# A change to a kernel

A Trainium2 kernel in Tile. Each change is traced through the code before it is run; then its result is given, and at the end why.

## The inputs

From the reference program:

~~~python
D_MODEL = 1024
BATCH = 1
SEQ = 256
DEPTH = 2
DEC_BATCH = 1
DEC_SEQ = 256
PAST_LEN = 128
N_META = 16
GRID_W = 64
BLOCK = 128
PAD = BLOCK - N_META
RET_HEADS = 4
RET_QK_DIM = 128
RET_V_DIM = 256
ATT_HEADS = 8
ATT_KV_HEADS = 2
ATT_HEAD_DIM = 128
D_FF = ((8 * D_MODEL + 3 * 256 - 1) // (3 * 256)) * 256
ROPE_BASE = 10000.0
NORM_EPS = 1e-6
RET_QK_W = RET_HEADS * RET_QK_DIM
RET_V_W = RET_HEADS * RET_V_DIM
ATT_Q_W = ATT_HEADS * ATT_HEAD_DIM
ATT_KV_W = ATT_KV_HEADS * ATT_HEAD_DIM
IN_SPLITS = (RET_QK_W, RET_QK_W, RET_V_W, RET_V_W, ATT_Q_W, ATT_KV_W, ATT_KV_W, D_MODEL, D_MODEL)
IN_WIDTH = RET_QK_W * 2 + RET_V_W * 2 + ATT_Q_W + ATT_KV_W * 2 + D_MODEL * 2
kernel_name = "hybrid_retention_gqa_encoder"
_drawn_inputs = setup_inputs
def setup_inputs(seed: int = 0) -> dict:
    key = jax.random.key(seed)
    ks = jax.random.split(key, 20)
    nrm = jax.random.normal
    base_decay = 5.0 + jnp.arange(RET_HEADS, dtype=jnp.float32)
    return {
        'x_prompt': nrm(ks[0], (BATCH, SEQ, D_MODEL), jnp.float32),
        'x_sample': nrm(ks[1], (DEC_BATCH, DEC_SEQ, D_MODEL), jnp.float32),
        'meta_tokens': nrm(ks[2], (N_META, D_MODEL), jnp.float32),
        'norm_mix': 1.0 + 0.02 * nrm(ks[3], (DEPTH, D_MODEL), jnp.float32),
        'w_in': nrm(ks[4], (DEPTH, D_MODEL, IN_WIDTH), jnp.float32) * D_MODEL ** -0.5,
        'ret_decay': base_decay[None, None, :] + 0.1 * nrm(ks[5], (DEPTH, 2, RET_HEADS), jnp.float32),
        'q_norm': 1.0 + 0.02 * nrm(ks[6], (DEPTH, ATT_HEAD_DIM), jnp.float32),
        'k_norm': 1.0 + 0.02 * nrm(ks[7], (DEPTH, ATT_HEAD_DIM), jnp.float32),
        'w_ret_o': nrm(ks[8], (DEPTH, RET_V_W, D_MODEL), jnp.float32) * RET_V_W ** -0.5,
        'w_att_o': nrm(ks[9], (DEPTH, ATT_Q_W, D_MODEL), jnp.float32) * ATT_Q_W ** -0.5,
        'w_out': nrm(ks[10], (DEPTH, D_MODEL, D_MODEL), jnp.float32) * D_MODEL ** -0.5,
        'norm_ffn': 1.0 + 0.02 * nrm(ks[11], (DEPTH, D_MODEL), jnp.float32),
        'w_ffn_in': nrm(ks[12], (DEPTH, D_MODEL, 2 * D_FF), jnp.float32) * D_MODEL ** -0.5,
        'w_ffn_out': nrm(ks[13], (DEPTH, D_FF, D_MODEL), jnp.float32) * D_FF ** -0.5,
        'norm_final': 1.0 + 0.02 * nrm(ks[14], (D_MODEL,), jnp.float32),
    }
def setup_inputs(seed=0):
    import zlib
    import numpy as np
    out = dict(_drawn_inputs(seed))
    spreads = {}
    factors = {'norm_mix': 2.756, 'q_norm': 8.0, 'k_norm': 8.0, 'norm_ffn': 2.759, 'norm_final': 2.874}
    for name, (base, spread) in spreads.items():
        noise = np.random.default_rng([zlib.crc32(name.encode()), seed]).standard_normal(out[name].shape)
        drawn = base * np.exp(spread * noise) if base else spread * noise
        out[name] = __import__('jax').numpy.asarray(drawn.astype(out[name].dtype))
    for name, factor in factors.items():
        out[name] = (out[name] * factor).astype(out[name].dtype)
    return out
~~~

## The kernel

This version passes the check below. Parts that the changes do not touch are left out, as marked.

~~~python
import math
from contextlib import ExitStack
import numpy as np
import concourse.bass as bass
import concourse.tile as tile
from concourse import mybir
from concourse.masks import make_identity
F32 = mybir.dt.float32
F16 = mybir.dt.float16
I32 = mybir.dt.int32
F32R = mybir.dt.float32r
AF = mybir.ActivationFunctionType
# ... lines 13 to 15 left out
DRAM = bass.MemoryType.DRAM
P = 128
D = 1024
KT = 8
S = 256
M = 16
N = S + M
DEPTH = 2
DFF = 2816
NF = DFF // P
EPS = 1e-6
# ... lines 27 to 35 stand in the diff
    W_IN[_n] = (W_IN[_n], _c)
W_IN = {k: o for k, (o, _) in W_IN.items()}
NCST = (2 * DEPTH + 1) * KT + 2 * DEPTH + DEPTH * 8
KCH = ((16, 128, 0), (144, 128, 1))
def tables():
    f = np.float32
    lin = np.arange(64, dtype=f) * (f(1) / f(63))
# ... lines 43 to 48 left out
    rows = np.concatenate([zeros, np.repeat(np.arange(S // 64, dtype=f), 64)])
# ... lines 50 to 56 left out
    tab = [np.concatenate([c, c]), np.concatenate([s, -s])]
    cr, sr = cs(rowa)
    cc, sc = cs(cola)
    tab += [np.concatenate([cr, cr, cc, cc]), np.concatenate([-sr, sr, -sc, sc])]
    rope = np.ascontiguousarray(np.stack(tab, axis=1))
    w = np.arange(DW, dtype=f)[None, :] - f(144) - np.arange(P, dtype=f)[:, None]
    rel = np.ascontiguousarray(np.stack([np.maximum(w, 0), np.maximum(-w, 0)], axis=1))
    return rope.astype(f), rel.astype(np.float16)
def hybrid_kernel(tc, ctx, a, y_dram):
    nc = tc.nc
    V, A, T, G = nc.vector, nc.scalar, nc.tensor, nc.gpsimd
# ... lines 68 to 74 stand in the diff
    psa = ctx.enter_context(tc.tile_pool(name="psa", bufs=6 - NLIN, space=PSUM))
    dpool = ctx.enter_context(tc.tile_pool(name="dpool", bufs=1, space=DRAM))
    def f32(t):
        return t.bitcast(F32)
    def lin(name="lin"):
        return psl.tile([P, 512], F32, tag="lin", name=name)
# ... lines 81 to 112 stand in the diff
    turn = {"v": 0, "p": 0, "m": 0}
    def nxt(kind, ring):
        turn[kind] += 1
        return ring[(turn[kind] - 1) % len(ring)]
    lg = const.tile([P, DEPTH * 8], F32, name="lg")
    def decays():
        A.activation(lg, dec, AF.Exp, scale=-math.log(2.0))
        V.tensor_scalar(lg, lg, -1.0, 1.0, ALU.mult, ALU.add)
        A.activation(lg, lg, AF.Ln)
    def unit_ap(key):
        l, kind, j = key
# ... lines 124 to 131 left out
        if kind == "fu":
            return a["w_ffn_in"][l, NF + j], KT
        if kind[:2] == "fo":
            f0, f1 = GROUPS[int(kind[2:])]
            return a["w_ffn_out"][l, j][:, f0:f1], f1 - f0
        return a["w_in"][l, W_IN[kind] + j], KT
    wq, wready = [], {}
    def prefetch(n):
# ... lines 140 to 181 stand in the diff
            nb = 9
            V.transpose(b[:, S:], ps[:, :32])
        y = rsqrt(b[:, :nb * 32].rearrange("p (b j) -> p b j", j=32)[:, :, 0], n, c)
        if c0 == 0:
            V.transpose(r[:, :32], y[:, 8:9].to_broadcast([P, 32]))
# ... lines 187 to 215 stand in the diff
            f(*args)
    def L(key, s, post):
        prog.append((key, s, post))
    def do(f, *args):
        prog.append((None, f, args))
    def layer(l):
        first = l == 0
        q0 = 0 if first else M
        st = {}
        def m0(s, c0=0):
            return M if first and s else c0
# ... lines 227 to 266 stand in the diff
                else:
                    st[kind, "meta"] = q
            st[kind, s] = q
            if kind == "rq":
                later(DR, ret_s, s, hr)
        def val1(ps, key):
            vt = tmpt("vt")
# ... lines 274 to 277 left out
        def val2(key):
            vt = st.pop(("vt", key))
            pt = att("vps")
            for c, w, i in KCH:
                T.transpose(pt[:, i * P:(i + 1) * P], vt[:, c:c + w], ident)
            v = E["wk"].tile([P, 2, 2, P], F32R, tag="v", name="v", bufs=E["nv"])
            split(v[:, 0], v[:, 1], pt[:, :2 * P].rearrange("p (c d) -> p c d", c=2))
            if first and key[2]:
                v80 = st.pop(("v80", key[:2]))
            else:
                T.transpose(pt[:M, 2 * P:3 * P], vt[:, :M], ident)
                v80 = nxt("v", v80s)
                mp = pt[:M, 2 * P:3 * P]
                A.copy(v80[0:16], mp)
                A.copy(v80[64:80], mp)
                V.tensor_tensor(v80[32:48], mp, f32(v80)[0:16], ALU.subtract)
                st["v80", key[:2]] = v80
# ... lines 295 to 305 stand in the diff
            T.matmul(out, lq[:, 0, c:c + w], r[:, 0, r0:r1], start=True, stop=False)
            T.matmul(out, lq[:, 0, c:c + w], r[:, 1, r0:r1], start=False, stop=False)
            T.matmul(out, lq[:, 1, c:c + w], r[:, 0, r0:r1], start=False, stop=True)
        def att_k1(ps, g, s):
# ... lines 310 to 359 stand in the diff
            V.scalar_tensor_tensor(nb, mx, -1.0, r, ALU.mult, ALU.mult)
            ps = []
            for i in range(m):
                p = tmpt("p")
                A.activation(p[:rows], sc[:, i], AF.Exp, scale=r[:, i:i + 1], bias=nb[:, i:i + 1],
                             accum_out=sm[:, i:i + 1])
                ps.append(p)
            V.reciprocal(rs, sm)
            for i in range(m):
# ... lines 369 to 390 stand in the diff
            A.copy(p80[0:16, M:], tp[:M, :S])
            A.copy(p80[32:48, M:], tp[:M, :S])
            V.tensor_tensor(p80[64:80, M:], tp[:M, :S], f32(p80)[0:16, M:], ALU.subtract)
            st["pt", s, hq] = (pt, p80)
            later(DO, att_o, s, hq)
# ... lines 396 to 402 stand in the diff
                ss = att("mss")
                T.matmul(ss[:64, 0:1], E["sqm", g], ones[:, :1], start=True, stop=True)
                st["mr", g] = rsqrt(ss[:64, 0:1], P, QSC, rows=64)
            r = st["mr", g]
            sc = pss.tile([P, 2, 512], F32, tag="sc", name="msc")[:64, :1, :N]
            qk_mm(sc[:, 0], E["qm", g], 0, 64, st["k", g, s], 0, N)
            st["mp", s, g] = softmax(sc, 1, 64, r)[0]
            later(DT, meta_t, s, g)
        def meta_t(s, g):
            p = st.pop(("mp", s, g))
            tp = att("mtp")
# ... lines 414 to 416 left out
            ptm = E["wk"].tile([P, 2, 2, 64], F32R, tag="ptm", name="ptm", bufs=1)
            split(ptm[:, 0], ptm[:, 1], tp[:, :P].rearrange("p (c d) -> p c d", c=2))
            p80 = nxt("m", pm80s)
# ... lines 420 to 422 left out
            st["mpt", s, g] = (ptm, p80)
            later(DO, meta_o, s, g)
        def meta_o(s, g):
            ptm, p80 = st.pop(("mpt", s, g))
            po = att("mpo")
            pv(po, *st["v", ("a", g, s)], ptm, p80, 0, 64)
            for j in range(4):
# ... lines 430 to 475 stand in the diff
            A.copy(p80[32:48, q0:], t[:M, q0:])
            V.tensor_tensor(p80[64:80, q0:], t[:M, q0:], f32(p80)[0:16, q0:], ALU.subtract)
            st["rpt", s] = (pt, p80)
        def ret_o1(s, hr):
            pt, p80 = st.pop(("rpt", s))
# ... lines 481 to 487 stand in the diff
                V.tensor_tensor(g, g, po[:, q0:N], ALU.mult)
            V.tensor_tensor(sqs[0], sqs[0], sqs[1], ALU.add)
            later(DN, ret_o2, s, hr, sqs[0])
        def ret_o2(s, hr, sq):
            r = colsum([sq], q0, 2 * P, 0.5)
# ... lines 493 to 507 stand in the diff
                if first:
                    nc.gpsimd.dma_start(E["h"][s], a["x"][s])
                else:
# ... lines 511 to 529 stand in the diff
                later(1, norm_apply, s, DEPTH + l, q0)
        def open_ffn():
            E["cm"].close()
            E["c1"] = ExitStack()
            E["wk"] = E["c1"].enter_context(tc.tile_pool(name=f"wkf{l}", bufs=1))
            E["xh"], E["xl"] = grid("xh", F32R), grid("xl", F32R)
        def open_group(gi):
            n = GROUPS[gi][1] - GROUPS[gi][0]
            pool, tg = ((act, "o"), (E["wk"], "g"))[gi % 2]
            E["g", gi] = grid(tg + "h", F32R, pool=pool, n=n), grid(tg + "l", F32R, pool=pool, n=n)
        def fin_fa(ps, s, f):
            st["fa", s, f] = ps
# ... lines 542 to 565 stand in the diff
        X = lambda: (E["xh"], E["xl"])
        O = lambda: (E["oh"], E["ol"])
# ... lines 568 to 692 stand in the diff
        else:
# ... lines 694 to 701 stand in the diff
def kernel(**inputs):
    import concourse.bacc as bacc
    from concourse.bass_utils import run_bass_kernel_spmd
    v = {k: np.asarray(x) for k, x in inputs.items()}
    def units(w):
        l, k, n = w.shape
# ... lines 708 to 710 left out
    rope, rel = tables()
    x = np.stack([np.concatenate([v["meta_tokens"], v[n][0]]) for n in ("x_prompt", "x_sample")])
    host = {
# ... lines 714 to 719 left out
        "rel": rel,
    }
    for name in ("w_in", "w_ret_o", "w_att_o", "w_out", "w_ffn_in", "w_ffn_out"):
        host[name] = units(v[name])
    nc = bacc.Bacc("TRN2", target_bir_lowering=False, num_devices=1)
    arrays, aps = {}, {}
# ... lines 726 to 734 stand in the diff
~~~

## The check

Each version is built for the chip and then run in the instruction-level simulator with its race detector on. The run must end, and the outputs must be finite and agree with the reference within bounds. A version can fail by a data race, a semaphore race, a deadlock, NaN or inf, wrong values, a read of memory that it has not written, or a refusal by the build. The simulator fills memory that was never written with NaN and refuses most reads of bytes that still belong to an earlier tile. Tile gives a tile its slot at its first write; tiles of one tag take their slots in the order in which the code first writes them, while other ready work may be reordered; a deadlock over slots is found when the kernel is built.

## Change 1, to the kernel above

~~~diff
--- before.py
+++ after.py
@@ -27,9 +27,13 @@
 QSC = 128.0 ** -0.5
 GROUPS = ((0, 8), (8, 15), (15, 22))
 DW = 16 + 128 + 272
-NST, NW, AHEAD, NTMP, NLIN, NQK = 2, 4, 2, 8, 3, 8
+BOTH, WARM, NSOLO = 2, 14, (4, 2)
+NST, NK = 3, 4
+NWK = ((8, 0, 5), (4, 2, 5))
+NAO = ((2, 0, 2), (2, 2, 2), (2, 0, 2), (2, 2, 0))
+NW, AHEAD, NTMP, NLIN = 4, 2, ((8, 0), (4, 4)), 3
 DV, DS, DT, DO, DR, DN = 1, 3, 3, 2, 2, 1
-FQ = ((2, 2), (2, 2), (2, 2), (2, 1), (1, 2), (1, 1), (1, 1))
+FQ = ((2, 2), (2, 2), (2, 2), (2, 2), (1, 2), (1, 2), (1, 1), (1, 1))
 W_IN = {}
 for _n, _c in (("rq", 4), ("rk", 4), ("rv", 8), ("rg", 8), ("aq", 8), ("ak", 2), ("av", 2), ("gr", 8), ("ga", 8)):
     W_IN[_n] = sum(c for _, c in W_IN.values())
@@ -68,7 +72,7 @@
     const = ctx.enter_context(tc.tile_pool(name="const", bufs=1))
     act = ctx.enter_context(tc.tile_pool(name="act", bufs=1))
     wts = ctx.enter_context(tc.tile_pool(name="wts", bufs=1))
-    tmp = ctx.enter_context(tc.tile_pool(name="tmp", bufs=NTMP))
+    rows = ctx.enter_context(tc.tile_pool(name="rows", bufs=1))
     sml = ctx.enter_context(tc.tile_pool(name="sml", bufs=24))
     psl = ctx.enter_context(tc.tile_pool(name="psl", bufs=NLIN, space=PSUM))
     pss = ctx.enter_context(tc.tile_pool(name="pss", bufs=1, space=PSUM))
@@ -81,32 +85,47 @@
     def att(name="att"):
         return psa.tile([P, 512], F32, tag="att", name=name)
     def tmpt(name):
-        return tmp.tile([P, N], F32, tag="t", name=name)
+        return E["tmp"].tile([P, N], F32, tag="t", name=name, bufs=E["nt"][0])
     def small(name, w=1):
         return sml.tile([P, w], F32, tag="s", name=name)
     def grid(tag, dtype, pool=act, n=KT):
-        return [pool.tile([P, n, N], dtype, tag=f"{tag}{s}", name=f"{tag}{s}") for s in range(2)]
+        t = pool.tile([P, n, 2, N], dtype, tag=tag, name=tag)
+        return [t[:, :, 0], t[:, :, 1], t[:, :, :, M:]]
+    def at(g, s, j, c0):
+        return g[s][:, j] if s == BOTH else g[s][:, j, c0:]
+    def of(ps, s, c0):
+        return ps.rearrange("p (s n) -> p s n", s=2) if s == BOTH else ps[:, c0:N]
+    def scratch(name, s, c0):
+        if s == BOTH:
+            return E["tmp"].tile([P, 2, S], F32, tag="t2", name=name, bufs=E["nt"][1])
+        return tmpt(name)[:, c0:]
+    def tab(i, s, c0, q=slice(None)):
+        if s == BOTH:
+            t = rope[q, i, M:].unsqueeze(1)
+            return t.to_broadcast([t.shape[0], 2, S])
+        return rope[q, i, c0:]
     E = {"h": grid("f", F32)}
+    def open_tmp(l):
+        if l:
+            E["ct"].close()
+        E["ct"], E["nt"] = ExitStack(), NTMP[l]
+        E["tmp"] = E["ct"].enter_context(tc.tile_pool(name=f"tmp{l}", bufs=1))
+    open_tmp(0)
     cst = const.tile([P, NCST], F32, name="cst")
     rope = const.tile([P, 4, N], F32, name="rope")
     nc.gpsimd.dma_start(cst, a["cst"])
-    for k in range(0, KT, 2):
-        nc.sync.dma_start(E["h"][0][:, k:k + 2], a["x"][0, :, k:k + 2])
-    for k in range(0, KT, 4):
-        nc.gpsimd.dma_start(E["h"][1][:, k:k + 4], a["x"][1, :, k:k + 4])
-    nc.gpsimd.dma_start(rope, a["rope"])
     ident = const.tile([P, P], F32, name="ident")
-    make_identity(nc, ident)
     ones = const.tile([P, P], F32, name="ones")
     V.memset(ones, 1.0)
+    make_identity(nc, ident)
     lnscb = const.tile([P, 1], F32, name="lnscb")
     V.memset(lnscb, math.log(QSC))
     ng = (2 * DEPTH + 1) * KT
     gains = cst[:, :ng].rearrange("p (g k) -> p g k", k=KT)
     qkg = cst[:, ng:ng + 2 * DEPTH]
     dec = cst[:, ng + 2 * DEPTH:]
-    v80s = [const.tile([80, P], F32R, name=f"v80_{i}") for i in range(6)]
-    p80s = [const.tile([80, N], F32R, name=f"p80_{i}") for i in range(3)]
+    v80s = [const.tile([80, P], F32R, name=f"v80_{i}") for i in range(5)]
+    p80s = [const.tile([80, N], F32R, name=f"p80_{i}") for i in range(2)]
     pm80s = [const.tile([80, 64], F32R, name=f"pm80_{i}") for i in range(2)]
     for t in v80s + p80s + pm80s:
         G.memset(f32(t), 0.0)
@@ -140,42 +159,53 @@
         while len(wready) < min(n, len(wq)):
             key = wq[len(wready)]
             ap, kt = unit_ap(key)
-            st = wts.tile([P, KT, P], F32, tag="st", name="wst", bufs=NST)
             wh = wts.tile([P, KT, P], F32R, tag="wh", name="wh", bufs=NW)
             wl = wts.tile([P, KT, P], F32R, tag="wl", name="wl", bufs=NW)
-            nc.sync.dma_start(st[:, :kt], ap)
-            A.copy(wh[:, :kt], st[:, :kt])
-            V.tensor_tensor(wl[:, :kt], st[:, :kt], f32(wh)[:, :kt], ALU.subtract)
+            for k in range(0, kt, NK):
+                n = min(NK, kt - k)
+                st = wts.tile([P, NK, P], F32, tag="st", name="wst", bufs=NST)
+                nc.sync.dma_start(st[:, :n], ap[:, k:k + n])
+                A.copy(wh[:, k:k + n], st[:, :n])
+                V.tensor_tensor(wl[:, k:k + n], st[:, :n], f32(wh)[:, k:k + n], ALU.subtract)
             wready[key] = (wh, wl, kt)
-    def mm(ps, key, rhs_hi, rhs_lo, c0, c1):
+    def mm(ps, key, hi, lo, s, c0):
         prefetch(wq.index(key) + 1 + AHEAD)
         wh, wl, kt = wready[key]
+        out = of(ps, s, c0)
         for k in range(kt):
-            T.matmul(ps[:, c0:c1], wh[:, k], rhs_hi[:, k, c0:c1], start=(k == 0), stop=False)
-            T.matmul(ps[:, c0:c1], wh[:, k], rhs_lo[:, k, c0:c1], start=False, stop=False)
-            T.matmul(ps[:, c0:c1], wl[:, k], rhs_hi[:, k, c0:c1], start=False, stop=(k == kt - 1))
+            T.matmul(out, wh[:, k], at(hi, s, k, c0), start=(k == 0), stop=False)
+            T.matmul(out, wh[:, k], at(lo, s, k, c0), start=False, stop=False)
+            T.matmul(out, wl[:, k], at(hi, s, k, c0), start=False, stop=(k == kt - 1))
     def split(dst_hi, dst_lo, src):
         A.copy(dst_hi, src)
         V.tensor_tensor(dst_lo, src, f32(dst_hi), ALU.subtract)
     def tanh(out, ps):
         A.activation(out, ps, AF.Tanh, scale=0.5)
+    def mean_eps(x, ss, n):
+        V.tensor_scalar(x, ss, 1.0 / n, EPS, ALU.mult, ALU.add)
     def rsqrt(ss, n, c=1.0, rows=P):
-        m = ss.shape[1]
-        x, r, w = (small(nm, m)[:rows] for nm in ("rx", "rr", "rw"))
-        V.tensor_scalar(x, ss, 1.0 / n, EPS, ALU.mult, ALU.add)
+        x = small("rx", ss.shape[1])[:rows]
+        mean_eps(x, ss, n)
+        return newton(x, c)
+    def newton(x, c):
+        rows, m = x.shape
+        r, w = (small(nm, m)[:rows] for nm in ("rr", "rw"))
+        f = 0.375 * c
         V.tensor_scalar(r.bitcast(I32), x.bitcast(I32), -0.5, float(0x5F3759DF), ALU.mult, ALU.add)
-        for i in range(3):
-            f = c if i == 2 else 1.0
-            V.tensor_tensor(w, r, r, ALU.mult)
-            V.scalar_tensor_tensor(w, w, -0.5 * f, x, ALU.mult, ALU.mult)
-            V.scalar_tensor_tensor(r, w, 1.5 * f, r, ALU.add, ALU.mult)
+        V.tensor_tensor(w, r, r, ALU.mult)
+        V.scalar_tensor_tensor(w, w, -0.5 * f, x, ALU.mult, ALU.mult)
+        V.scalar_tensor_tensor(r, w, 1.5 * f, r, ALU.add, ALU.mult)
+        V.tensor_tensor(w, r, r, ALU.mult)
+        V.scalar_tensor_tensor(w, w, 1.0 / (f * f), x, ALU.mult, ALU.mult)
+        V.scalar_tensor_tensor(w, w, -10.0 / 3, w, ALU.add, ALU.mult)
+        V.scalar_tensor_tensor(r, w, 5.0, r, ALU.add, ALU.mult)
         return r
-    def colsum(sqs, c0, n, c=1.0):
+    def colsum(sqs, c0, n, c=1.0, out=None):
         ps = att("css")
         for j, sq in enumerate(sqs):
             T.matmul(ps[:, c0:N], ones, sq, start=(j == 0), stop=(j == len(sqs) - 1))
-        r = tmp.tile([P, N], F32, tag="r", name="r", bufs=2)
-        b = tmp.tile([P, S + 32], F32, tag="rb", name="rb", bufs=1)
+        r = rows.tile([P, N], F32, tag="r", name="r", bufs=2) if out is None else out
+        b = rows.tile([P, S + 32], F32, tag="rb", name="rb")
         nb = 8
         V.transpose(b[:, :S], ps[:, M:N])
         if c0 == 0:
@@ -187,29 +217,43 @@
         V.transpose(r[:, M:], y[:, :8].unsqueeze(2).to_broadcast([P, 8, 32]))
         return r
     acc = {}
-    def norm_add(s, ht, c0, last=False):
-        sq = tmpt("sq")
-        A.activation(sq[:, c0:], ht[:, c0:], AF.Square)
-        if s not in acc:
-            acc[s] = [tmp.tile([P, N], F32, tag="acc", name="acc", bufs=2)[:, c0:]]
-            V.tensor_copy(acc[s][0], sq[:, c0:])
-        elif last:
-            acc[s].append(sq[:, c0:])
+    def norm_add(s, ht, c0, j):
+        sq = scratch("sq", s, c0)
+        A.activation(sq, ht, AF.Square)
+        if j == 0:
+            if s != 1:
+                acc["t"] = rows.tile([P, 2, N], F32, tag="acc", name="acc")[:, :, c0:]
+            if s != BOTH:
+                acc[s] = [acc["t"][:, s]]
+            else:
+                acc[0], acc[1], acc[BOTH] = [acc["t"][:, 0]], [acc["t"][:, 1]], [acc["t"]]
+            V.tensor_copy(acc[s][0], sq)
+        elif j == KT - 1:
+            acc[s].append(sq)
         else:
-            V.tensor_tensor(acc[s][0], acc[s][0], sq[:, c0:], ALU.add)
+            V.tensor_tensor(acc[s][0], acc[s][0], sq, ALU.add)
     def norm_apply(s, gi, c0):
         r = colsum(acc.pop(s), c0, D)
         for k in range(KT):
-            t = tmpt("xn")
-            V.scalar_tensor_tensor(t[:, c0:], E["h"][s][:, k, c0:], gains[:, gi, k:k + 1], r[:, c0:],
-                                   ALU.mult, ALU.mult)
-            split(E["xh"][s][:, k, c0:], E["xl"][s][:, k, c0:], t[:, c0:])
+            later(k // 2 if s else 0, norm_split, s, gi, c0, r, k)
+        due(slot[0])
+    def norm_split(s, gi, c0, r, k):
+        t = tmpt("xn")[:, c0:]
+        V.scalar_tensor_tensor(t, E["h"][s][:, k, c0:], gains[:, gi, k:k + 1], r[:, c0:], ALU.mult, ALU.mult)
+        split(E["xh"][s][:, k, c0:], E["xl"][s][:, k, c0:], t)
     prog, steps, slot = [], [], [0]
     def later(d, f, *args):
         steps.append((slot[0] + d, f, args))
     def due(upto):
         while True:
             i = next((i for i, x in enumerate(steps) if x[0] <= upto), None)
+            if i is None:
+                return
+            _, f, args = steps.pop(i)
+            f(*args)
+    def flush(kinds):
+        while True:
+            i = next((i for i, x in enumerate(steps) if x[1] in kinds), None)
             if i is None:
                 return
             _, f, args = steps.pop(i)
@@ -227,40 +271,49 @@
         def open_mixer():
             E["xh"], E["xl"] = grid("xh", F32R), grid("xl", F32R)
         def open_att():
-            E["nqk"], E["nv"] = NQK, 4
+            E["nqk"], E["nqk2"], E["nv"] = NWK[l]
             if not first:
                 E["c1"].close()
-            E["oh"], E["ol"] = grid("oh", F32R), grid("ol", F32R)
+                open_tmp(l)
             if not first:
-                E["hd"] = dpool.tile([2, P, KT, S], F32, name="hd")
-                for s in range(2):
-                    nc.gpsimd.dma_start(E["hd"][s], E["h"][s][:, :, M:])
+                E["oh"], E["ol"] = grid("oh", F32R), grid("ol", F32R)
             E["sg"] = grid("f", F32)
             E["cm"], E["c1"] = ExitStack(), ExitStack()
             mpp = E["cm"].enter_context(tc.tile_pool(name=f"mp{l}", bufs=1))
             E["mp"] = grid("mp", F32, pool=mpp)
             E["wk"] = E["c1"].enter_context(tc.tile_pool(name=f"wka{l}", bufs=1))
+            E["rel"] = E["wk"].tile([P, 2, DW], F16, name="rel")
+            nc.sync.dma_start(E["rel"], a["rel"])
         def qkt(name):
             return E["wk"].tile([P, 2, N], F32R, tag="qk", name=name, bufs=E["nqk"])
-        def rope_ret(ps, c0):
-            t, u = tmpt("rt"), tmpt("ru")
-            V.tensor_tensor(t[:, c0:], ps[:, c0:N], rope[:, 0, c0:], ALU.mult)
+        def qkt2(name):
+            return E["wk"].tile([P, 2, 2, S], F32R, tag="qk2", name=name, bufs=E["nqk2"])
+        def rope_ret(p, s, c0):
+            t, u = scratch("rt", s, c0), scratch("ru", s, c0)
+            V.tensor_tensor(t, p, tab(0, s, c0), ALU.mult)
             for a0, b0 in ((0, 64), (64, 0)):
-                V.tensor_tensor(u[a0:a0 + 64, c0:], ps[b0:b0 + 64, c0:N], rope[b0:b0 + 64, 1, c0:], ALU.mult)
-            V.tensor_tensor(t[:, c0:], t[:, c0:], u[:, c0:], ALU.add)
+                V.tensor_tensor(u[a0:a0 + 64], p[b0:b0 + 64], tab(1, s, c0, slice(b0, b0 + 64)), ALU.mult)
+            V.tensor_tensor(t, t, u, ALU.add)
             return t
-        def rope_ax(ps, gi, c0):
-            t, u = tmpt("at"), tmpt("au")
+        def rope_ax(p, gi, s, c0):
+            t, u = scratch("at", s, c0), scratch("au", s, c0)
             for a0, b0 in ((0, 32), (32, 0), (64, 96), (96, 64)):
-                A.mul(u[a0:a0 + 32, c0:], ps[b0:b0 + 32, c0:N], qkg[b0:b0 + 32, gi:gi + 1])
-            V.scalar_tensor_tensor(t[:, c0:], ps[:, c0:N], qkg[:, gi:gi + 1], rope[:, 2, c0:], ALU.mult, ALU.mult)
-            V.tensor_tensor(u[:, c0:], u[:, c0:], rope[:, 3, c0:], ALU.mult)
-            V.tensor_tensor(t[:, c0:], t[:, c0:], u[:, c0:], ALU.add)
+                A.mul(u[a0:a0 + 32], p[b0:b0 + 32], qkg[b0:b0 + 32, gi:gi + 1])
+            V.scalar_tensor_tensor(t, p, qkg[:, gi:gi + 1], tab(2, s, c0), ALU.mult, ALU.mult)
+            V.tensor_tensor(u, u, tab(3, s, c0), ALU.mult)
+            V.tensor_tensor(t, t, u, ALU.add)
             return t
         def ret_qk(ps, kind, hr, s, c0):
-            t = rope_ret(ps, c0)
+            t = rope_ret(of(ps, s, c0), s, c0)
+            if s == BOTH:
+                q = qkt2(kind)
+                split(q[:, 0], q[:, 1], t)
+                for i in range(2):
+                    st[kind, i] = q[:, :, i]
+                    later(DR + 2 * i, ret_s, i, hr)
+                return
             q = qkt(kind)
-            split(q[:, 0, c0:], q[:, 1, c0:], t[:, c0:])
+            split(q[:, 0, c0:], q[:, 1, c0:], t)
             if first:
                 if s:
                     A.copy(q[:, :, :M], f32(st[kind, "meta"])[:, :, :M])
@@ -295,11 +348,11 @@
             st["v", key] = (v, v80)
             if key[0] == "r" and key[1] % 2:
                 later(DV, ret_o1, key[2], key[1] // 2)
-        def pv(ps, v, v80, pt, p80, c0, c1):
+        def pv(ps, v, v80, pt, p80, c0, c1, o=0):
             n = 0
             for i in range(2):
                 for vi, pi in ((0, 0), (0, 1), (1, 0)):
-                    T.matmul(ps[:, c0:c1], v[:, vi, i], pt[:, pi, i, c0:c1], start=(n == 0), stop=False)
+                    T.matmul(ps[:, c0:c1], v[:, vi, i], pt[:, pi, i, c0 - o:c1 - o], start=(n == 0), stop=False)
                     n += 1
             T.matmul(ps[:, c0:c1], v80, p80[:, c0:c1], start=False, stop=True)
         def qk_mm(out, lq, c, w, r, r0, r1):
@@ -310,50 +363,59 @@
             c0 = m0(s)
             sq = tmpt("ksq")
             A.activation(sq[:, c0:], ps[:, c0:N], AF.Square)
-            st["k", g, s] = (rope_ax(ps, 2 * l + 1, c0), sq)
+            st["k", g, s] = (rope_ax(ps[:, c0:N], 2 * l + 1, s, c0), sq)
             later(1, att_k2, g, s)
         def att_k2(g, s):
             c0 = m0(s)
             t, sq = st["k", g, s]
             r = colsum([sq[:, c0:]], c0, P)
-            V.tensor_tensor(t[:, c0:], t[:, c0:], r[:, c0:], ALU.mult)
+            V.tensor_tensor(t, t, r[:, c0:], ALU.mult)
             k = qkt("k")
-            split(k[:, 0, c0:], k[:, 1, c0:], t[:, c0:])
+            split(k[:, 0, c0:], k[:, 1, c0:], t)
             if first and s:
                 A.copy(k[:, :, :M], f32(st["k", g, 0])[:, :, :M])
             st["k", g, s] = k
         def att_q1(ps, s, hq):
             g, j = divmod(hq, 4)
-            sq = tmpt("qsq")
-            A.activation(sq[:, M:], ps[:, M:N], AF.Square)
-            c0 = m0(s, q0)
-            t = rope_ax(ps, 2 * l, c0)
-            q = qkt("q")
-            split(q[:, 0, M:], q[:, 1, M:], t[:, M:])
-            if c0 == 0:
-                if j == 0:
-                    E["qm", g] = E["wk"].tile([P, 2, 64], F32R, tag="qm", name="qm", bufs=2)
-                    E["sqm", g] = E["wk"].tile([P, 64], F32, tag="sqm", name="sqm")
-                qm, sqm = E["qm", g], E["sqm", g]
-                A.activation(sqm[:, j * M:(j + 1) * M], ps[:, :M], AF.Square)
-                split(qm[:, 0, j * M:(j + 1) * M], qm[:, 1, j * M:(j + 1) * M], t[:, :M])
-            st["q", s, hq] = (q, sq)
+            sq = scratch("qsq", s, M)
+            A.activation(sq, of(ps, s, M), AF.Square)
+            if s == BOTH:
+                p = of(ps, s, M)
+                st["sq", 0], st["sq", 1] = sq[:, 0], sq[:, 1]
+                t = rope_ax(p, 2 * l, s, M)
+                q = qkt2("q")
+                split(q[:, 0], q[:, 1], t)
+                for i in range(2):
+                    st["q", i, hq] = q[:, :, i]
+            else:
+                st["sq", s] = sq
+                c0 = m0(s, q0)
+                t = rope_ax(ps[:, c0:N], 2 * l, s, c0)
+                q = qkt("q")
+                split(q[:, 0, M:], q[:, 1, M:], t[:, M - c0:])
+                if c0 == 0:
+                    if j == 0:
+                        E["qm", g] = E["wk"].tile([P, 2, 64], F32R, tag="qm", name="qm", bufs=2)
+                        E["sqm", g] = E["wk"].tile([P, 64], F32, tag="sqm", name="sqm")
+                    qm, sqm = E["qm", g], E["sqm", g]
+                    A.activation(sqm[:, j * M:(j + 1) * M], ps[:, :M], AF.Square)
+                    split(qm[:, 0, j * M:(j + 1) * M], qm[:, 1, j * M:(j + 1) * M], t[:, :M])
+                st["q", s, hq] = q[:, :, M:]
             if s:
-                later(1, att_q2, hq)
+                later(1, att_q2, hq, (st["sq", 0], st["sq", 1]))
                 for s_ in range(2):
                     later(DS + 3 * s_, att_s, s_, hq)
                     if first and j == 3:
                         later(DS + 3 * s_ + 1, meta_s, s_, g)
-        def att_q2(hq):
+        def att_q2(hq, sqs):
             ss = att("qss")
             for s in range(2):
                 for i in range(2):
                     o = 4 * s + 2 * i
-                    T.matmul(ss[:, o:o + 1], st["q", s, hq][1][:, M + i * P:M + (i + 1) * P], ones[:, :1],
-                             start=True, stop=True)
+                    T.matmul(ss[:, o:o + 1], sqs[s][:, i * P:(i + 1) * P], ones[:, :1], start=True, stop=True)
             r = rsqrt(ss[:, :8].rearrange("p (a b) -> p a b", b=2)[:, :, 0], P, QSC)
             for s in range(2):
-                st["q", s, hq] = (st["q", s, hq][0], r[:, 2 * s:2 * s + 2])
+                st["qr", s, hq] = r[:, 2 * s:2 * s + 2]
         def softmax(sc, m, rows, r):
             mx, nb, sm, rs = (small(nm, m)[:rows] for nm in ("mx", "nb", "sm", "rs"))
             V.tensor_reduce(mx, sc, AX.X, ALU.max)
@@ -369,22 +431,22 @@
                 V.tensor_scalar(ps[i][:rows], ps[i][:rows], rs[:, i:i + 1], None, ALU.mult)
             return ps
         def att_s(s, hq):
-            q, r = st.pop(("q", s, hq))
+            q, r = st.pop(("q", s, hq)), st.pop(("qr", s, hq))
             sc = pss.tile([P, 2, 512], F32, tag="sc", name="sc")
             for i in range(2):
-                qk_mm(sc[:, i, :N], q, M + i * P, P, st["k", hq // 4, s], 0, N)
+                qk_mm(sc[:, i, :N], q, i * P, P, st["k", hq // 4, s], 0, N)
             st["p", s, hq] = softmax(sc[:, :, :N], 2, P, r)
             later(DT, att_t, s, hq)
         def att_t(s, hq):
             ps = st.pop(("p", s, hq))
-            pt = E["wk"].tile([P, 2, 2, N], F32R, tag="pt", name="pt", bufs=2)
+            pt = E["wk"].tile([P, 2, 2, N - q0], F32R, tag="pt", name="pt", bufs=2)
             p80 = nxt("p", p80s)
             tp = att("ptp")
             for c, w, i in KCH:
                 for j in range(2):
                     o = i * S + j * P
                     T.transpose(tp[:, o:o + P], ps[j][:, c:c + w], ident)
-            split(pt[:, 0, :, M:], pt[:, 1, :, M:], tp.rearrange("p (c q) -> p c q", c=2))
+            split(pt[:, 0, :, M - q0:], pt[:, 1, :, M - q0:], tp.rearrange("p (c q) -> p c q", c=2))
             tp = att("ptm")
             for j in range(2):
                 T.transpose(tp[:M, j * P:(j + 1) * P], ps[j][:, :M], ident)
@@ -396,7 +458,7 @@
         def att_o(s, hq):
             pt, p80 = st.pop(("pt", s, hq))
             po = att("po")
-            pv(po, *st["v", ("a", hq // 4, s)], pt, p80, M, N)
+            pv(po, *st["v", ("a", hq // 4, s)], pt, p80, M, N, q0)
             split(E["oh"][s][:, hq, M:], E["ol"][s][:, hq, M:], po[:, M:N])
         def meta_s(s, g):
             if s == 0:
@@ -430,46 +492,44 @@
                 split(E["oh"][s][:, 4 * g + j, :M], E["ol"][s][:, 4 * g + j, :M], po[:, j * M:(j + 1) * M])
         def fin_rg(ps, s, j):
             c0 = m0(s, q0)
-            t, u = tmpt("gt")[:, c0:], E["sg"][s][:, j, c0:]
-            tanh(t, ps[:, c0:N])
-            V.scalar_tensor_tensor(u, t, 1.0, ps[:, c0:N], ALU.add, ALU.mult)
+            p, t, u = of(ps, s, c0), scratch("gt", s, c0), at(E["sg"], s, j, c0)
+            tanh(t, p)
+            V.scalar_tensor_tensor(u, t, 1.0, p, ALU.add, ALU.mult)
             if first and s and j == KT - 1:
                 G.tensor_copy(E["sg"][1][:, :, :M], E["sg"][0][:, :, :M])
         def fin_ga(ps, s, j):
             c0 = m0(s, q0)
-            tanh(E["mp"][s][:, j, c0:], ps[:, c0:N])
+            p = of(ps, s, c0)
+            if ("r", s) in st:
+                t = tmpt("gs")[:, c0:]
+                V.tensor_tensor(t, p, st["r", s][:, c0:], ALU.mult)
+                p = t
+            tanh(at(E["mp"], s, j, c0), p)
             if first and s and j == KT - 1:
                 G.tensor_copy(E["mp"][1][:, :, :M], E["mp"][0][:, :, :M])
         def fin_ao(ps, s, j):
-            m = E["mp"][s][:, j, q0:]
-            V.scalar_tensor_tensor(m, m, 1.0, ps[:, q0:N], ALU.add, ALU.mult)
-        def open_ret():
-            E["nqk"], E["nv"] = 6, 5
-            E["c1"].close()
-            E["c1"] = ExitStack()
-            E["wk"] = E["c1"].enter_context(tc.tile_pool(name=f"wkr{l}", bufs=1))
-            E["rel"] = E["wk"].tile([P, 2, DW], F16, name="rel")
-            nc.scalar.dma_start(E["rel"], a["rel"])
+            m = at(E["mp"], s, j, q0)
+            V.scalar_tensor_tensor(m, m, 1.0, of(ps, s, q0), ALU.add, ALU.mult)
         def ret_d(hr):
             rel = E["rel"]
-            dm = E["wk"].tile([P, DW], F32, tag="dm", name="dm", bufs=2)
+            dm = E["wk"].tile([P, DW], F32, tag="dm", name="dm")
             V.tensor_scalar(dm, rel[:, 1], lg[:, l * 8 + 4 + hr:l * 8 + 5 + hr], None, ALU.mult)
             V.scalar_tensor_tensor(dm, rel[:, 0], lg[:, l * 8 + hr:l * 8 + 1 + hr], dm, ALU.mult, ALU.add)
             A.activation(dm, dm, AF.Exp, bias=lnscb)
             st["dm", hr] = dm
         def ret_s(s, hr):
             q, k, dm = st.pop(("rq", s)), st.pop(("rk", s)), st["dm", hr]
-            pt = E["wk"].tile([P, 2, 2, N], F32R, tag="pt", name="rpt", bufs=2)
+            pt = E["wk"].tile([P, 2, 2, N - q0], F32R, tag="pt", name="rpt", bufs=2)
             p80 = nxt("p", p80s)
             for c, w, i in KCH:
                 sc = att("rsc")
-                qk_mm(sc[:, q0:N], k, c, w, q, q0, N)
+                qk_mm(sc[:, q0:N], k, c, w, q, 0, N - q0)
                 t = tmpt("rs")
                 b0 = 144 - c
                 V.tensor_tensor(t[:, q0:], sc[:, q0:N], dm[:, b0 + q0:b0 + N], ALU.mult)
-                split(pt[:, 0, i, q0:], pt[:, 1, i, q0:], t[:, q0:])
+                split(pt[:, 0, i], pt[:, 1, i], t[:, q0:])
             sc = att("rsm")
-            qk_mm(sc[:M, q0:N], k, 0, M, q, q0, N)
+            qk_mm(sc[:M, q0:N], k, 0, M, q, 0, N - q0)
             t = tmpt("rsmt")
             V.tensor_tensor(t[:M, q0:], sc[:M, q0:N], dm[:M, 144 + q0:144 + N], ALU.mult)
             A.copy(p80[0:16, q0:], t[:M, q0:])
@@ -481,7 +541,7 @@
             sqs = []
             for i in range(2):
                 po = att("rpo")
-                pv(po, *st.pop(("v", ("r", 2 * hr + i, s))), pt, p80, q0, N)
+                pv(po, *st.pop(("v", ("r", 2 * hr + i, s))), pt, p80, q0, N, q0)
                 g = E["sg"][s][:, 2 * hr + i, q0:]
                 sqs.append(tmpt("rsq")[:, q0:])
                 A.activation(sqs[i], po[:, q0:N], AF.Square)
@@ -493,15 +553,18 @@
             for i in range(2):
                 g = E["sg"][s][:, 2 * hr + i, q0:]
                 V.tensor_tensor(g, g, r[:, q0:], ALU.mult)
+            if hr == 3:
+                retg(s, hr)
+        def open_o():
+            E["oh"], E["ol"] = grid("oh", F32R), grid("ol", F32R)
+        def retg(s, hr):
+            j = 2 * hr
+            split(E["oh"][s][:, j:j + 2, q0:], E["ol"][s][:, j:j + 2, q0:], E["sg"][s][:, j:j + 2, q0:])
         def close_ret():
             E["c1"].close()
             E["c1"] = E["cm"].enter_context(ExitStack())
             wk = E["c1"].enter_context(tc.tile_pool(name=f"wkm{l}", bufs=1))
-            E["oh"], E["ol"] = grid("oh", F32R), grid("ol", F32R)
             E["mh"], E["ml"] = grid("mh", F32R, pool=wk), grid("ml", F32R, pool=wk)
-        def retg(s):
-            for j in range(0, KT, 2):
-                split(E["oh"][s][:, j:j + 2, q0:], E["ol"][s][:, j:j + 2, q0:], E["sg"][s][:, j:j + 2, q0:])
         def load_h():
             E["h"] = grid("f", F32)
             for s in range(2):
@@ -511,19 +574,20 @@
                     nc.gpsimd.dma_start(E["h"][s][:, :, M:], E["hd"][s])
         def fin_gr(ps, s, j):
             c0 = m0(s, q0)
-            st["th", s, j] = tmpt("th")
-            tanh(st["th", s, j][:, c0:], ps[:, c0:N])
+            t = scratch("th", s, 0 if first else M)
+            st["th", s, j] = t
+            tanh(t if s == BOTH else t[:, c0 - N:], of(ps, s, c0))
             if first and s:
-                G.tensor_copy(st["th", 1, j][:, :M], st["th", 0, j][:, :M])
+                G.tensor_copy(t[:, :M], st["th", 0, j][:, :M])
         def fin_ro(ps, s, j):
-            t = st.pop(("th", s, j))[:, q0:]
-            V.scalar_tensor_tensor(t, t, 1.0, ps[:, q0:N], ALU.add, ALU.mult)
-            V.tensor_tensor(t, t, E["mp"][s][:, j, q0:], ALU.add)
-            split(E["mh"][s][:, j, q0:], E["ml"][s][:, j, q0:], t)
+            t = st["th", s, j]
+            V.scalar_tensor_tensor(t, t, 1.0, of(ps, s, q0), ALU.add, ALU.mult)
+            V.tensor_tensor(t, t, at(E["mp"], s, j, q0), ALU.add)
+            split(at(E["mh"], s, j, q0), at(E["ml"], s, j, q0), t)
         def fin_wo(ps, s, j):
-            hh = E["h"][s][:, j]
-            V.scalar_tensor_tensor(hh[:, q0:], ps[:, q0:N], 0.5, hh[:, q0:], ALU.mult, ALU.add)
-            norm_add(s, hh, q0, j == KT - 1)
+            hh = at(E["h"], s, j, q0)
+            V.scalar_tensor_tensor(hh, of(ps, s, q0), 0.5, hh, ALU.mult, ALU.add)
+            norm_add(s, hh, q0, j)
             if j == KT - 1:
                 if s == 0:
                     later(1, open_ffn)
@@ -542,24 +606,26 @@
         def fin_fu(pu, s, f):
             gi = next(i for i, (f0, f1) in enumerate(GROUPS) if f0 <= f < f1)
             i = f - GROUPS[gi][0]
-            pa = st.pop(("fa", s, f))
-            t = tmpt("ft")[:, q0:]
-            tanh(t, pa[:, q0:N])
-            V.scalar_tensor_tensor(t, t, 1.0, pa[:, q0:N], ALU.add, ALU.mult)
-            V.tensor_tensor(t, t, pu[:, q0:N], ALU.mult)
+            pa = of(st.pop(("fa", s, f)), s, q0)
+            t = scratch("ft", s, q0)
+            tanh(t, pa)
+            V.scalar_tensor_tensor(t, t, 1.0, pa, ALU.add, ALU.mult)
+            V.tensor_tensor(t, t, of(pu, s, q0), ALU.mult)
             gh, gl = E["g", gi]
-            split(gh[s][:, i, q0:], gl[s][:, i, q0:], t)
+            split(at(gh, s, i, q0), at(gl, s, i, q0), t)
         def fin_fo(ps, s, j, last):
-            hh = E["h"][s][:, j]
-            V.scalar_tensor_tensor(hh[:, q0:], ps[:, q0:N], 0.5, hh[:, q0:], ALU.mult, ALU.add)
+            hh = at(E["h"], s, j, q0)
+            V.scalar_tensor_tensor(hh, of(ps, s, q0), 0.5, hh, ALU.mult, ALU.add)
             if last:
-                norm_add(s, hh, q0, j == KT - 1)
+                norm_add(s, hh, q0, j)
             if last and j == KT - 1:
                 if l == DEPTH - 1:
                     later(1, final, s)
                 else:
                     if s == 0:
+                        E["hd"] = dpool.tile([2, P, KT, S], F32, name="hd")
                         later(1, open_mixer)
+                    nc.gpsimd.dma_start(E["hd"][s], E["h"][s][:, :, M:])
                     later(1, norm_apply, s, l + 1, 0)
                     if s == 1:
                         later(1, layers[l + 1])
@@ -568,125 +634,161 @@
         MM = lambda: (E["mh"], E["ml"])
         def U(kind, j, s, rhs, c0, post, *args, bank=lin):
             L((l, kind, j), s, (rhs, c0, post, args, bank))
+        pair = (0, 1) if first else (BOTH,)
         fillers = []
-        for j in range(KT):
-            for s in range(2):
-                fillers.append(("rg", j, s, X, m0(s, q0), fin_rg, s, j))
-        for j in range(KT):
-            for s in range(2):
-                fillers.append(("ga", j, s, X, m0(s, q0), fin_ga, s, j))
-        for j in range(KT):
-            for s in range(2):
-                fillers.append(("ao", j, s, O, q0, fin_ao, s, j))
+        for kind, rhs, post in (("rg", X, fin_rg), ("ga", X, fin_ga), ("ao", O, fin_ao)):
+            for j in range(KT):
+                if kind == "ga" and j < NSOLO[l]:
+                    continue
+                for s in pair:
+                    fillers.append((kind, j, s, rhs, q0 if kind == "ao" else m0(s, q0), post, s, j))
         def F(n):
-            for _ in range(n):
-                if fillers:
-                    U(*fillers.pop(0))
+            while n > 0 and fillers:
+                f = fillers.pop(0)
+                U(*f)
+                n -= len(pair) % 2 + 1
+        def open_first():
+            open_mixer()
+            E["uh"], E["ul"] = grid("oh", F32R), grid("ol", F32R)
+            st["rt"] = rows.tile([P, 2, N], F32, tag="acc", name="r0")
+        def x_split(s):
+            c0, prev = m0(s), None
+            for k in range(KT):
+                h, g = E["h"][s][:, k, c0:], gains[:, l, k:k + 1]
+                A.mul(E["uh"][s][:, k, c0:], h, g)
+                V.scalar_tensor_tensor(E["ul"][s][:, k, c0:], h, g, f32(E["uh"][s])[:, k, c0:],
+                                       ALU.mult, ALU.subtract)
+        def x_scale(s):
+            c0 = m0(s)
+            sqs = []
+            for k in range(KT):
+                sq = tmpt("xsq")[:, c0:]
+                A.activation(sq, E["h"][s][:, k, c0:], AF.Square)
+                sqs.append(sq)
+            st["r", s] = colsum(sqs, c0, D, out=st["rt"][:, s])
+        def close_first():
+            for s in range(2):
+                del st["r", s]
+            E["oh"], E["ol"] = grid("oh", F32R), grid("ol", F32R)
+        layers[l] = open_att
+        def KV(g):
+            for s in range(2):
+                U("ak", g, s, X, m0(s), att_k1, g, s)
+            for s in range(2):
+                U("av", g, s, X, m0(s), val1, ("a", g, s))
+        def Q(hq):
+            for s in pair:
+                U("aq", hq, s, X, m0(s, q0), att_q1, s, hq)
+                F(FQ[hq][s] if first else sum(FQ[hq]))
+        UX = lambda: (E["uh"], E["ul"])
         if first:
-            do(open_mixer)
-            do(norm_apply, 0, l, 0)
-            do(norm_first, 1, first_sq)
-            do(first_pool.close)
-            do(later, 1, norm_apply, 1, l, M)
-            do(later, 1, open_att)
+            do(open_first)
+            do(x_split, 0)
+            do(open_att)
+            for s in range(2):
+                for j in range(NSOLO[0]):
+                    U("ga", j, s, UX, m0(s), lambda ps, *args: later(1, fin_ga, ps, *args), s, j)
+                    if j == 0:
+                        do(x_scale, s)
+                        for k in range(KT):
+                            do(lambda s=s, k=k: later(1 + k // 2, norm_split, s, l, m0(s), st["r", s], k))
+                        if s == 0:
+                            do(x_split, 1)
+            do(later, 1, close_first)
             do(later, 8, decays)
-        layers[l] = open_att
-        def Q(hq):
-            for s in range(2):
-                U("aq", hq, s, X, m0(s, q0), att_q1, s, hq)
-                F(FQ[hq - 1][s])
-        def KV(g):
-            for s in range(2):
-                U("ak", g, s, X, m0(s), att_k1, g, s)
-            for s in range(2):
-                U("av", g, s, X, m0(s), val1, ("a", g, s))
-        F0 = [fillers.pop(0), fillers.pop(0)]
-        for s in range(2):
-            U("ak", 0, s, X, m0(s), att_k1, 0, s)
-            U("av", 0, s, X, m0(s), val1, ("a", 0, s))
-            U("aq", 0, s, X, m0(s, q0), att_q1, s, 0)
-            U(*F0[s])
-        F(2)
-        for hq in range(1, 8):
+            KV(0)
+        else:
+            for s in range(2):
+                U("ak", 0, s, X, 0, att_k1, 0, s)
+                U("ga", 0, s, X, q0, fin_ga, s, 0)
+                U("av", 0, s, X, 0, val1, ("a", 0, s))
+                U("ga", 1, s, X, q0, fin_ga, s, 1)
+        for hq in range(8):
             if hq == 3:
                 KV(1)
             Q(hq)
-        F(32 - 4 - sum(map(sum, FQ)))
-        do(due, 1 << 30)
-        do(open_ret)
+        while fillers and fillers[0][0] != "ao":
+            F(1)
         do(ret_d, 0)
+        def rv(j):
+            for s in range(2):
+                U("rv", j, s, X, m0(s), val1, ("r", j, s))
         for hr in range(4):
             for s in range(2):
                 U("rk", hr, s, X, m0(s), ret_qk, "rk", hr, s, m0(s))
-            for s in range(2):
+            if hr == 0:
+                rv(0)
+                do(flush, (att_s, att_t, att_o, meta_s, meta_t, meta_o))
+            for s in pair:
                 U("rq", hr, s, X, m0(s, q0), ret_qk, "rq", hr, s, m0(s, q0))
-            F(2)
+            F(NAO[hr][0])
             if hr < 3:
                 do(ret_d, hr + 1)
-            for i in range(2):
-                for s in range(2):
-                    U("rv", 2 * hr + i, s, X, m0(s), val1, ("r", 2 * hr + i, s))
-                F(2)
-        F(99)
-        do(due, 1 << 30)
-        do(close_ret)
+            if hr:
+                rv(2 * hr)
+                F(NAO[hr][1])
+                if hr == 3:
+                    do(open_o)
+                    for h in range(3):
+                        for s in range(2):
+                            do(later, 2 * h + s, retg, s, h)
+            rv(2 * hr + 1)
+            F(NAO[hr][2])
         for i in range(0, KT, 2):
-            for s in range(2):
+            for s in pair:
                 for j in (i, i + 1):
                     U("gr", j, s, X, m0(s, q0), fin_gr, s, j)
-                if i == 0:
-                    do(retg, s)
             if i == 0:
+                do(due, 1 << 30)
+                do(close_ret)
                 do(load_h)
-            for s in range(2):
+            for s in pair:
                 for j in (i, i + 1):
                     U("ro", j, s, O, q0, fin_ro, s, j)
-        for js in ((0, 1), (2, 3), (4, 5, 6, 7)):
-            for s in range(2):
-                for j in js:
-                    U("wo", j, s, MM, q0, fin_wo, s, j)
+        def out(kind, rhs, post, *args):
+            for js, ss in (((0, 1), pair), ((2, 3), pair), ((4, 5, 6, 7), range(2))):
+                for s in ss:
+                    for j in js:
+                        U(kind, j, s, rhs, q0, post, s, j, *args)
+        out("wo", MM, fin_wo)
         for gi, (f0, f1) in enumerate(GROUPS):
             do(open_group, gi)
             fs = list(range(f0, f1))
-            blocks = [fs[:2]] + [[f] for f in fs[2:]] if gi == 0 else [[f] for f in fs]
-            for b in blocks:
-                for s in range(2):
+            blocks = [(fs[:2], range(2))] + [([f], pair) for f in fs[2:]] if gi == 0 else [([f], pair) for f in fs]
+            for b, ss in blocks:
+                for s in ss:
                     for f in b:
                         U("fa", f, s, X, q0, fin_fa, s, f)
                         U("fu", f, s, X, q0, fin_fu, s, f, bank=att)
-            G_ = (lambda gi: lambda: E["g", gi])(gi)
-            for js in ((0, 1), (2, 3), (4, 5, 6, 7)):
-                for s in range(2):
-                    for j in js:
-                        U(f"fo{gi}", j, s, G_, q0, fin_fo, s, j, gi == 2)
+            out(f"fo{gi}", (lambda gi: lambda: E["g", gi])(gi), fin_fo, gi == 2)
     def final(s):
         r = colsum(acc.pop(s), M, D)
-        for k in range(KT):
-            t = tmpt("y")
-            V.scalar_tensor_tensor(t[:, M:], E["h"][s][:, k, M:], gains[:, 2 * DEPTH, k:k + 1], r[:, M:],
-                                   ALU.mult, ALU.mult)
-            nc.sync.dma_start(y_dram[s, k], t[:, M:])
+        for k in range(0, KT, 2):
+            later(k // 2 if s == 0 else 0, final_out, s, k, r)
+    def final_out(s, k, r):
+        for i in (k, k + 1):
+            y = E["h"][s][:, i, M:]
+            V.scalar_tensor_tensor(y, y, gains[:, 2 * DEPTH, i:i + 1], r[:, M:], ALU.mult, ALU.mult)
+        q = nc.sync if k % 4 else nc.scalar
+        q.dma_start(y_dram[s, :, k:k + 2], E["h"][s][:, k:k + 2, M:])
     layers = {}
-    def norm_first(s, pool):
-        for k in range(0, KT, 2):
-            sq = pool.tile([P, 2, N], F32, tag="sq2", name="sq2", bufs=4)
-            A.activation(sq, E["h"][s][:, k:k + 2], AF.Square)
-            if k:
-                V.tensor_tensor(sq, sq, prev, ALU.add)
-            prev = sq
-        c0 = M * s
-        acc[s] = [tmpt("acc0")[:, c0:]]
-        V.tensor_tensor(acc[s][0], prev[:, 0, c0:], prev[:, 1, c0:], ALU.add)
-    first_pool = ExitStack()
-    first_sq = first_pool.enter_context(tc.tile_pool(name="first", bufs=1))
-    do(norm_first, 0, first_sq)
     for l in range(DEPTH):
         layer(l)
     do(due, 1 << 30)
-    do(lambda: E["c1"].close())
+    do(lambda: (E["c1"].close(), E["ct"].close()))
     for op in prog:
         if op[0] is not None and op[0] not in wq:
             wq.append(op[0])
+    ps = att("warm")
+    for i in range(WARM):
+        T.matmul(ps[:, :P], ones, ones, start=True, stop=True)
+    prefetch(1)
+    for k in range(0, KT, 2):
+        nc.sync.dma_start(E["h"][0][:, k:k + 2], a["x"][0, :, k:k + 2])
+    prefetch(2)
+    nc.sync.dma_start(rope, a["rope"])
+    for k in range(0, KT, 4):
+        nc.sync.dma_start(E["h"][1][:, k:k + 4], a["x"][1, :, k:k + 4])
     for key, f, rest in prog:
         if key is None:
             f(*rest)
@@ -694,8 +796,8 @@
             rhs, c0, post, args, bank = rest
             hi, lo = rhs()
             ps = bank(key[1])
-            mm(ps, key, hi[f], lo[f], c0, N)
-            slot[0] += 1
+            mm(ps, key, hi, lo, f, c0)
+            slot[0] += 2 if f == BOTH else 1
             post(ps, *args)
             due(slot[0])
     due(1 << 30)
@@ -726,9 +828,9 @@
     for name, arr in host.items():
         arrays["in_" + name] = np.ascontiguousarray(arr)
         aps[name] = nc.dram_tensor("in_" + name, arr.shape, mybir.dt.from_np(arr.dtype), kind="ExternalInput").ap()
-    y_dram = nc.dram_tensor("out_y", (2, KT, P, S), F32, kind="ExternalOutput").ap()
+    y_dram = nc.dram_tensor("out_y", (2, P, KT, S), F32, kind="ExternalOutput").ap()
     with tile.TileContext(nc) as tc, ExitStack() as ctx:
         hybrid_kernel(tc, ctx, aps, y_dram)
     r = run_bass_kernel_spmd(nc, [arrays], core_ids=[0])
-    y = r.results[0]["out_y"].reshape(2, D, S).transpose(0, 2, 1)
+    y = r.results[0]["out_y"].transpose(0, 3, 2, 1).reshape(2, S, D)
     return np.ascontiguousarray(y[0:1]), np.ascontiguousarray(y[1:2])
~~~

### Trace

**Step 1. Hunks in order.**
- Constants: `FQ` grows to eight pairs; `NSOLO = (4, 2)`; per-layer `NWK`, `NTMP`; `NAO`.
- Pools: `rows` replaces `tmp`; `tmp{l}` is opened per layer; `grid` becomes one `[P, n, 2, N]` tile with a `BOTH` view; rings `v80s` 6→5, `p80s` 3→2.
- `prefetch` stages weights in chunks of 4 (`st`, 3 slots); `mm` may write a full 512-column bank.
- `newton` is rewritten; `colsum` takes `out`; `acc` is one tile; `norm_split` is deferred; `flush` is new.
- `open_att` closes `tmp0` in layer 1 and loads `rel`; the `hd` store moves to `fin_fo`; tags `qk2`, `t2` are new.
- Rope, `pv`, `att_*`, `ret_*`, `fin_*` take offsets and `BOTH` views; `open_ret` is removed, so retention shares `wka`.
- Program: filler list, `F`, `x_split`/`x_scale` prologue, `Q` over eight heads, `open_o`, `out`.
- `final_out` scales `h` in place; warm-up matmuls; loads move; new output layout.

**Step 2. SBUF space, bytes per partition.** `act`: 5 × 17408 = 87040. `wts`: 8 × 4096 + 3 × 2048 = 38912. `rows`: 2176 + 1152 + 2176 = 5504. `sml`: 24 × 64 = 1536 (9 floats, taken as padded to 64). `const`: 256 + 4352 + 512 + 512 + 32 + 2560 + 2176 + 512 + 64 = 10976. Base 143968.
- Layer 0 adds `tmp0` 8704, `mp` 17408, `wka0` 1664 + 17408 + 10240 + 8704 + 1024 + 256 + 1024 + 1664 = 41984: total 212064.
- Layer 1 adds 12544 + 17408 + (1664 + 8704 + 8192 + 10240 + 8192 + 1664 = 38656): total 212576.

The Trainium skill ("SBUF — State Buffer") gives about 208 KiB usable. Both fit, the second by a few hundred bytes.

**Step 3. Layer-0 prologue.** `ga0` s=0 ends at slot 1; `fin_ga` is due at 2, after `x_scale(0)` has set `st["r", 0]`. `norm_split` for s=0 fires at slots 2–5 and for s=1 at 6–9. `ga3` s=1 ends at slot 8. At slot 9, after `ak` s=0, the list runs `norm_split` k=6,7, then `fin_ga(1,3)`, then `close_first`. So `ak` s=1 at slot 10 reads a fully written `xh[1][:, :, 16:]`. `close_first` makes a fresh `E["oh"]` with tag `oh` in the one-slot `act` pool, over the bytes of `E["uh"]`.

**Step 4. Does the filler list last until attention ends in layer 0?** The list is built by `for kind, rhs, post in (("rg", ...), ("ga", ...), ("ao", O, fin_ao))`, with `if kind == "ga" and j < NSOLO[l]: continue`. With `pair = (0, 1)` and `NSOLO[0] = 4`:
- `rg`: 8 × 2 = 16 entries.
- `ga`: j = 4..7, 8 entries.
- Entry 25 is `("ao", 0, 0, O, 0, fin_ao, 0, 0)`.

`F` subtracts `len(pair) % 2 + 1` = 1 per pop, and its loop `while n > 0 and fillers` does not test the kind. `Q(hq)` calls `F(FQ[hq][s])`. The running count of pops is:
- hq 0..3: 4, 8, 12, 16.
- hq 4: 19; hq 5: 22; hq 6: 24.
- hq 7, s=0: pop 25; s=1: pop 26.

The demand is 26 against 24 safe entries. The guard `while fillers and fillers[0][0] != "ao"` comes after the loop over heads and does not restrain these pops. So `ao0` s=0 is queued directly after `aq7` s=0, and `ao0` s=1 directly after `aq7` s=1.

**Step 5. What does that unit read?** `mm` runs k = 0..7 over `at(hi, 0, k, 0)` = `E["oh"][0][:, k, 0:]`. The writers of `oh` are `att_o` (`E["oh"][s][:, hq, M:]`) and `meta_o` (`E["oh"][s][:, 4 * g + j, :M]`). Call a the slot of `aq6` s=1. `att_s(0,6)` is due at a+3, `att_t` at a+6, `att_o(0,6)` at a+8. The units run: filler a+1, `aq7` s=0 a+2, `ao0` s=0 a+3. At that point in program order:
- `att_o(0,6)` is not traced.
- `att_s(0,7)` is not even queued, since only `if s:` queues it.
- `meta_s(s, 1)` is queued by `aq7` s=1 (`first and j == 3`), so columns 0:16 of rows 4..7 have no writer either.

The tile already has its slot, because earlier heads wrote into it. The matmul at k=4 reads `oh[0][:, 4, :16]`, and k=6,7 read whole rows; `x_split(0)` wrote those bytes under the name `uh`. The later `split` calls follow this read in program order, so no schedule puts them first. This is a read of bytes that still belong to an earlier tile. The `flush` that completes `oh` stands six units later.

**Step 6. The same count in layer 1.** `pair = (BOTH,)`, two per pop: 8 `rg` + 6 `ga` = 14 entries. The sums 4,4,4,4,3,3,2,2 pop 2,2,2,2,2,2,1,1 = 14, which is exact, and the first `ao` follows `flush`.

**Step 7. `p80s` ring of two.** In layer 0, with heads four slots apart, `att_t` fires at a+6, a+9, a+10, a+13 and `att_o` at a+8, a+11. Each reader precedes the reuse of its tile. In layer 1 the flush order is `att_o(1,6)`, `att_t(1,7)`, `att_o(0,7)`, `att_o(1,7)`, all before the first `ret_s`.

**Step 8. `v80s` ring of five.** In layer 1, entry n overwrites entry n−5. `rv0` s=1 takes the tile of group 0, s=0, last read at head 3. `rv2` s=1 takes that of `rv0` s=0, which `ret_o1(0,0)` reads shortly after `rv1`. The delay in `val1` is in lines left out.

**Step 9. `tmp0` closed with tiles in use?** `att_k1(0,0)` of layer 1 takes `ksq`, `at`, `au` from `tmp0`; `open_att` closes that pool in the same slot, and `att_k2` reads them one slot later. How the builder orders this is not printed, and the Trainium skill does not say. It remains a possible build-time risk only.

**Step 10. Four `t` slots in layer 1.** At `KV(1)` two `p` tiles, `ksq` and `au` fill the slots, and `at` waits. The `css` matmul frees `ksq` without a `t` slot, and its `att` predecessor `po` is independent, so no cycle forms.

**Step 11. Remaining operands.** `BOTH` outputs are 2 × 256 fp32, one bank, which is the limit in the Trainium skill ("PSUM — Partial Sum Buffer"). `acc[BOTH]` covers j = 0..3 and the per-sequence views cover 4..6 on the same tile; the square of j = 7 is appended to `acc[s]`. `ret_s` reads `q` over `0:N - q0`, which matches both shapes. The output transpose gives d = k·128 + p.

**Step 12. Weighing.** Space fits narrowly, and the closed-pool use is only a possible build problem. The early `ao0` unit follows from printed counts, holds on every schedule, and comes in layer 0. The forecast is that the simulator refuses the matmul's read of `oh` rows that attention has not yet written.

Verdict before the run: it reads memory that it has not written, or goes out of bounds (chance of passing: 3 in 100).

### Result

The version read memory that it had not written, or went out of bounds.

~~~text
RuntimeError: Attempt to read data for sbuf tensor oh_661 (id: 109) accessed memory that's potentially conflicting with
  - oh_180 (line 92, 
~~~

## Trying a fix

Steps 4 and 5 found it: `oh_661` is the tile from `close_first`, and `oh_180`, to which "line 92" belongs, is `uh`; the message is cut. `FQ` must demand 24 in layer 0. Trimming heads 0 and 1 leaves the tail's spacing and layer 1's 14 pops.

~~~diff
--- before.py
+++ after.py
@@ -34,5 +34,5 @@
 NW, AHEAD, NTMP, NLIN = 4, 2, ((8, 0), (4, 4)), 3
 DV, DS, DT, DO, DR, DN = 1, 3, 3, 2, 2, 1
-FQ = ((2, 2), (2, 2), (2, 2), (2, 2), (1, 2), (1, 2), (1, 1), (1, 1))
+FQ = ((1, 2), (1, 2), (2, 2), (2, 2), (1, 2), (1, 2), (1, 1), (1, 1))
 W_IN = {}
 for _n, _c in (("rq", 4), ("rk", 4), ("rv", 8), ("rg", 8), ("aq", 8), ("ak", 2), ("av", 2), ("gr", 8), ("ga", 8)):
~~~

Layer 0 now pops 3+3+4+4+3+3+2+2 = 24, so the first `ao` follows `flush`. Its 16 `ao` entries end by `F(2)` of `hr` 3, before `open_o`. Layer 1 still pops 14. Heads 0 and 1 come five slots apart, within what the two-tile `p80s` ring bears. The main risk is a hidden fault in layer 1: the closed `tmp0` of step 9, or the `v80s` ring. Chance of passing: 70 in 100.

The patched version passed the check.

The run confirms the count: with 24 pops, layer 0 reaches its first `ao` after `flush`; it was not run on a chip. The patch cures the fault and keeps every part of the change; heads 0 and 1 each draw one filler unit fewer, so most of the later filler units come later in the program, and all 16 `ao` units follow the `flush`. The sum need not be 24, as the try has it: in layer 0 any sum up to 24 keeps that order, because the `while` guard after the loop draws the remaining safe entries. Another place is `F`, which still has no kind test, but a test there alone would take away the two units that space out head 7. The closed `tmp0` and the `v80s` ring, named as risks, raised no fault.

## Why change 1 failed

The rule comes from the code: an `ao` unit reads all eight rows of `E["oh"]`, so it must follow the `flush` that runs the remaining `att_o` and `meta_o`. `F` pops with no test of kind, so only the sums in `FQ` keep that order.

In the earlier kernel `F(32 - 4 - sum(map(sum, FQ)))` stopped at exactly 32 pops, and `do(due, 1 << 30)` followed.

A chip would be harmed too (not run): `fin_ao` multiplies the stale product into row 0 of `E["mp"]` in place.

The trace in hindsight. One step is false in part. Step 7 has layer 0 fire `att_t` at a+10 and a+13 and `att_o` at a+11, but for heads 6 and 7 the `flush` stands at a+9 and runs all three there, in the order `att_t(0,7)`, `att_o(1,6)`, `att_t(1,7)`. Each reader still precedes the reuse of its tile, so the step's conclusion stands. Steps 4 and 5 decided it. Step 5 undercounts the damage: `att_o(0,5)` is due at a+3, after that unit's `mm`, so row 5 is unwritten as well as rows 6 and 7. Step 2 guessed the padding of `sml`, step 8 rested on left-out lines of `val1`, and step 9 left the builder's handling of the closed `tmp0` open. The build of the failing version went through, which settles space, the builder's acceptance of the closed pool and the slots of step 10. The patched version keeps these and both rings unchanged and passes, which clears the rings and the use of `tmp0` after its close in the simulator, for the order that its own `FQ` gives.

To carry over. When a change alters the length of a filler list or the table that draws from it, add up the pops per layer against the entries that are safe before the flush. A guard placed after the loop does not limit pops made inside it.
